# Transformer block with latent attention, gated convolution and feed-forward, two sequences

A Trainium2 kernel in Tile, and a series of changes to it. Each change is traced through the code, then its result is given.

The kernel handles two sequences of 512 and 256 tokens as six blocks of 128 rows: blocks 0 to 3 belong to the first sequence, blocks 4 and 5 to the second. TensorE multiplies `F32R` pairs of a high and a low part with three matmuls per product, ScalarE and VectorE make the pairs and evacuate PSUM, and GpSimd computes the small inverse roots. The loop over `units` runs attention while VectorE works through the convolution taps; its later steps and the tail normalise both branches, and `out_add` adds each projected half of 512 columns into the residual `x1[b]`. Weights for the convolution half of that projection lie in the single-slot `arena` regions `sa0` and `sa1`, which `conv_w` fills. The scheduler derives the data waits from the tiles' accesses, and a slot passes on only when all accessors of its tile are done.

## The inputs

The reference program's inputs, by name, type and shape:

~~~text
x_prompt: float32 [1, 512, 1024]
x_sample: float32 [1, 256, 1024]
norm1_g: float32 [1, 1024]
w_in: float32 [1, 1024, 1696]
q_norm_g: float32 [1, 384]
w_uq: float32 [1, 384, 768]
kv_norm_g: float32 [1, 256]
w_ukv: float32 [1, 256, 1024]
dw_w: float32 [1, 31, 512]
dw_b: float32 [1, 512]
conv_ln_g: float32 [1, 512]
conv_ln_b: float32 [1, 512]
attn_out_g: float32 [1, 512]
conv_out_g: float32 [1, 512]
w_out: float32 [1, 1024, 1024]
norm2_g: float32 [1, 1024]
w_gate: float32 [1, 1024, 2816]
w_up: float32 [1, 1024, 2816]
w_down: float32 [1, 2816, 1024]
final_g: float32 [1024]
~~~

## The kernel

This version passes the check below. Parts that the changes do not touch are left out, as marked.

~~~python
import math
from contextlib import ExitStack
import numpy as np
import concourse.bass as bass
import concourse.tile as tile
from concourse import mybir
from concourse.masks import make_identity
from concourse._compat import with_exitstack
F32 = mybir.dt.float32
F32R = mybir.dt.float32r
BF16 = mybir.dt.bfloat16
AF = mybir.ActivationFunctionType
ALU = mybir.AluOpType
AX = mybir.AxisListType
PSUM = bass.MemoryType.PSUM
D = 1024
S0, S1 = 512, 256
T = S0 + S1
NB = T // 128
H, DN, DR, DV = 8, 64, 32, 64
DQ = DN + DR
QL, KL = 384, 256
CC = 512
KW = 31
PAD = 15
FF = 2816
NF = FF // 128
EPS = 1e-6
SCALE = DQ ** -0.5
C_G1, C_QG, C_KG, C_DW, C_DB, C_LG, C_LB, C_OG, C_COS, C_SIN = 0, 8, 11, 13, 137, 141, 145, 149, 157, 253
C_N = 349
RATE = {"A": 0.6, "B": 1.4, "C": 0.5, "D": 1.0, "S": 1.0, "F": 1.2}
SAMPLE_RATE = 0.2
TAPW = 4
# ... lines 35 to 51 left out
):
    nc = tc.nc
    ACT, DVE, POOL, PE = nc.scalar, nc.vector, nc.gpsimd, nc.tensor
    def pool(name, bufs=1, side="left", space=None, reuse="pool"):
        if space is None:
            cm = tc.tile_pool(name=name, bufs=bufs, side=side, reuse_waits=reuse)
        else:
            cm = tc.tile_pool(name=name, bufs=bufs, space=space, side=side, reuse_waits=reuse)
        es = ExitStack()
        p = es.enter_context(cm)
        return p, es.close
    cpool = ctx.enter_context(tc.tile_pool(name="cpool", bufs=1))
    small = ctx.enter_context(tc.tile_pool(name="small", bufs=4))
    stg = ctx.enter_context(tc.tile_pool(name="stg", bufs=4))
    arena = ctx.enter_context(tc.tile_pool(name="arena", bufs=1))
    dram = ctx.enter_context(tc.tile_pool(name="dram", bufs=1, space=bass.MemoryType.DRAM))
    NSA = 4608
    uid = [0]
    def nm(s):
        uid[0] += 1
        return f"{s}_{uid[0]}"
    def region(tag, cols, dtype):
        return arena.tile([128, cols], dtype, tag=tag, name=nm(tag))
    ra_ = region("ra", 12288, F32R)
    sas = [region(f"sa{i}", NSA, F32R) for i in range(2)]
    def load(src, cols):
        t = stg.tile([128, 1024], F32, tag="st", name=nm("st"))
        nc.sync.dma_start(t[:, :cols], src)
        return t
    last_act = [None]
    def split(dst_hi, dst_lo, src, scale=None):
        if scale is None:
            last_act[0] = ACT.copy(dst_hi, src)
            DVE.tensor_sub(dst_lo, src, dst_hi.bitcast(F32))
        else:
            ACT.activation(dst_hi, src, AF.Copy, scale=scale)
            DVE.scalar_tensor_tensor(dst_lo, src, scale, dst_hi.bitcast(F32), ALU.mult, ALU.subtract)
    def wsplit(wp, src, cols, scales=None):
        t = load(src, cols)
        hi, lo = wp(cols), wp(cols)
        if scales is None:
            split(hi, lo, t[:, :cols])
        else:
            n = cols // len(scales)
            for i, sc in enumerate(scales):
                sl = slice(i * n, (i + 1) * n)
                split(hi[:, sl], lo[:, sl], t[:, sl], sc)
        return hi, lo
    ident = cpool.tile([128, 128], F32, name="ident")
    make_identity(nc, ident)
    ones = cpool.tile([128, 128], F32, name="ones")
    DVE.memset(ones, 1.0)
    mhalf = cpool.tile([128, 8], F32, name="mhalf")
    DVE.memset(mhalf, -0.5)
    g1 = cpool.tile([128, 8], F32, name="g1")
    nc.scalar.dma_start(g1, cst[:, C_G1 : C_G1 + 8])
    c = cpool.tile([128, C_N], F32, name="c")
    r1 = cpool.tile([128, NB], F32, name="r1")
    r1sq = cpool.tile([128, NB], F32, name="r1sq")
    rsum = cpool.tile([128, NB, H], F32, name="rsum")
    asum = cpool.tile([128, NB, H], F32, name="asum")
    ngmx = cpool.tile([128, NB, H], F32, name="ngmx")
    fq = cpool.tile([128, NB], F32, name="fq")
    fms = cpool.tile([128, 2 * NB], F32, name="fms")
    def rpow(ms, scale, n, tag):
        v = small.tile([128, n], F32, tag=tag + "v", name=nm("v"))
        POOL.tensor_scalar(v, ms, scale, EPS, ALU.mult, ALU.add)
        r = small.tile([128, n], F32, tag=tag + "r", name=nm("r"))
        POOL.tensor_tensor(r, v, mhalf[:, :n], op=ALU.pow)
        return r
    SEQ = ((0, S0), (S0, S1))
    SB = ((0, 4), (4, 2))
    def rtiles(parts=128):
        at = {(0, 0): 0, (0, 1): 4096, (1, 0): 8192, (1, 1): 10240}
        return [
            [
                ra_[:parts, at[s, w] : at[s, w] + 8 * SEQ[s][1]].rearrange("p (k n) -> p k n", k=8)
                for w in range(2)
            ]
            for s in range(2)
        ]
    def sa(off, cols):
        i = off // NSA
        return sas[i][:, off - i * NSA : off - i * NSA + cols]
# ... lines 136 to 140 left out
    def wab(cols=1024):
        i = wturn[0] % 12
        wturn[0] += 1
        if i < 8:
            return sa(i // 4 * NSA + i % 4 * 1024, cols)
        return wab2.tile([128, cols], F32R, tag="w", name=nm("w"))
# ... lines 147 to 149 left out
    acc = [[accp.tile([128, n], F32, tag=f"acc{s}{i}", name=f"acc{s}{i}") for i in range(4)] for s, (_, n) in enumerate(SEQ)]
    u = [
        [up.tile([128, n + 2 * PAD], F32, tag=f"u{s}", name=f"u{s}{i}", bufs=4) for i in range(4)]
# ... lines 153 to 159 left out
    def conv_chunk(i, j):
        return wsplit(wab, wconv[i, j], 1024)
    ss = small.tile([128, NB], F32, tag="ss", name="ss")
    xr = [xrp.tile([128, D], F32, tag="xr", name=nm("xr"), bufs=2) for _ in range(NB)]
# ... lines 164 to 166 left out
    slab = [
        [acc[s][k // 2] if k % 2 else u[s][k // 2][:, PAD : PAD + n] for s, (_, n) in enumerate(SEQ)]
        for k in range(8)
    ]
    t0 = stg.tile([128, 1024], F32, tag="st", name=nm("st"))
    for k in range(8):
# ... lines 173 to 177 left out
        for s, (o, n) in enumerate(SEQ):
            (nc.scalar if k == 0 else nc.sync).dma_start(slab[k][s], xT[:, k, o : o + n])
        if k == 5:
            nc.sync.dma_start(c, cst)
# ... lines 182 to 191 left out
    rb = ta.tile([128, T], F32, name="rb")
    def build_rb():
        v1 = small.tile([128, NB], F32, tag="v1", name="v1")
        DVE.tensor_scalar(v1, ss, 1.0, EPS, ALU.mult, ALU.add)
        POOL.tensor_tensor(r1, v1, mhalf[:, :NB], op=ALU.pow)
        DVE.tensor_mul(r1sq, r1, r1)
        pr = [psA.tile([128, 512], F32, tag="p", name=nm("prb")) for _ in range(2)]
        for b in range(NB):
            dg = ta.tile([128, 128], F32, tag="dg", name=nm("dg"), bufs=3)
            DVE.tensor_scalar_mul(dg, ident, r1[:, b : b + 1])
            PE.matmul(pr[b // 4][:, (b % 4) * 128 : (b % 4 + 1) * 128], ones, dg, start=True, stop=True)
        for s, (o, n) in enumerate(SEQ):
            ACT.activation(rb[:, o : o + n], pr[s][:, :n], AF.Copy, scale=0.5)
    def conv_taps(i, s):
        w = lambda j: c[:, C_DW + i * KW + j : C_DW + i * KW + j + 1]
        n = SEQ[s][1]
        a, us = acc[s][i], u[s][i]
        ACT.activation(a, us[:, :n], AF.Identity, bias=c[:, C_DB + i : C_DB + i + 1], scale=w(0))
        for j in range(1, KW):
            yield n / 512, lambda j=j: DVE.scalar_tensor_tensor(a, us[:, j : j + n], w(j), a, ALU.mult, ALU.add)
    taps = [[], []]
    def next_tap(s):
        while taps[s]:
            g = taps[s].pop(0)
            nxt = next(g, None)
            if nxt is not None:
                taps[s].insert(min(TAPW - 1, len(taps[s])), g)
                return nxt
        return None
    pace = {"rate": 0.0, "due": 0.0, "s": SAMPLE_RATE}
    def tap_some(t):
        pace["due"] += t * (pace["rate"] if taps[0] else pace["rate"] * pace["s"])
        while pace["due"] > 0:
            nxt = next_tap(0) or next_tap(1)
            if nxt is None:
                pace["due"] = 0.0
                return
            cost, issue = nxt
            pace["due"] -= cost
            issue()
    def tap_all(s):
        while True:
            nxt = next_tap(s)
            if nxt is None:
                return
            nxt[1]()
    def pinned(ins):
        if pin[0]:
            tc.keep_in_program_order(ins)
    pin = [False]
    def mm(out, lhsT, rhs, start, stop):
        pinned(PE.matmul(out, lhsT, rhs, start=start, stop=stop))
        n = rhs.shape[-1]
        tap_some(n / 2400 * (4 if rhs.dtype == F32 else 1))
    pcs = {}
    pace["rate"] = RATE["A"]
    def glu(i):
        for s, (o, n) in enumerate(SEQ):
            t1 = ta.tile([128, 512], F32, tag="t1", name=nm("t1"), bufs=2)
            t2 = ta.tile([128, 512], F32, tag="t2", name=nm("t2"), bufs=2)
            DVE.tensor_mul(t1[:, :n], pcs[i][1][s], rb[:, o : o + n])
            ACT.activation(t1[:, :n], t1[:, :n], AF.Tanh)
            DVE.tensor_mul(t2[:, :n], pcs[i][0][s], rb[:, o : o + n])
            DVE.scalar_tensor_tensor(
                u[s][i][:, PAD : PAD + n], t1[:, :n], 1.0, t2[:, :n], ALU.add, ALU.mult
            )
            taps[s].append(conv_taps(i, s))
    WTN = [960] * 4 + [768] * 2
    wt_ch = []
    def wt_load():
        j = len(wt_ch)
        wt_ch.append(wsplit(wab, wtm[:, j * 960 : j * 960 + WTN[j]], WTN[j]))
    for i in range(4):
        pp = [psA.tile([128, 512], F32, tag="p", name=nm("pc")) for _ in range(3)]
        ps = [[pp[0], pp[2][:, :256]], [pp[1], pp[2][:, 256:]]]
        for k in range(8):
            hi, lo = wc[i, k // 4]
            if i == 1 and k == 6:
                build_rb()
                glu(0)
            if 0 < i < 3 and k % 4 == 3:
                wc[i + 1, k // 4] = conv_chunk(i + 1, k // 4)
            if i == 3 and k in (1, 3, 5, 6, 7):
                wt_load()
            if i > 1 and k == 1:
                glu(i - 1)
            for ag in range(2):
                o = (k % 4) * 256 + ag * 128
                for wt, w in ((hi, 0), (hi, 1), (lo, 0)):
                    for s in range(2):
                        mm(
                            ps[ag][s], wt[:, o : o + 128], hT[s][w][:, k, :],
                            start=(k == 0 and wt is hi and w == 0 and (s == 0 or ag == 0)),
                            stop=(k == 7 and wt is lo and (s == 0 or ag == 1)),
                        )
        pcs[i] = ps
# ... lines 288 to 291 left out
    def ring(p):
        return lambda cols: p.tile([128, cols], F32R, tag="w", name=nm("w"))
# ... lines 294 to 296 left out
    def wkv_load():
        kk = len(wkv)
        wkv.append(wsplit(ring(wkvp), wukv[:, kk, :], 1024, [c[:, C_KG + kk : C_KG + kk + 1]]))
    cq = [[cTp.tile([128, 3, n], F32R, name=f"cq{s}{w}") for w in range(2)] for s, (_, n) in enumerate(SEQ)]
    ck = [[cTp.tile([128, 2, n], F32R, name=f"ck{s}{w}") for w in range(2)] for s, (_, n) in enumerate(SEQ)]
    krope = cTp.tile([128, NB, DQ], F32, name="krope")
    POOL.memset(krope[:, :, :DN], 0.0)
    def rope(dst, src, b, n, tp):
        cs = c[:, None, C_COS + b * 16 : C_COS + (b + 1) * 16].to_broadcast([128, 2 * n, 16])
        sn = c[:, None, C_SIN + b * 16 : C_SIN + (b + 1) * 16].to_broadcast([128, 2 * n, 16])
        if tp is None:
            t_ = stg.tile([128, 1024], F32, tag="st", name=nm("st"))
# ... lines 309 to 312 left out
        else:
            tcs = tp.tile([128, n, 2, 16], F32, tag=f"rc{n}", name=nm("rc"), bufs=2)
            tsn = tp.tile([128, n, 2, 16], F32, tag=f"rs{n}", name=nm("rs"), bufs=2)
# ... lines 316 to 324 left out
    def loc(b):
        s = b // 4
        return s, slice((b % 4) * 128, (b % 4 + 1) * 128)
    def tm_mm(b, hook=None):
        pq = psA.tile([128, 512], F32, tag="p", name=nm("pq"))
        pt = psA.tile([128, 512], F32, tag="p", name=nm("pt"))
        s, bs = loc(b)
        for k in range(8):
            if k == 1 and hook:
                hook()
            jq, oq = cqw[k]
            jt, ot = tlw[k]
            for x, w in ((0, 0), (0, 1), (1, 0)):
                st, sp = (k == 0 and x == 0 and w == 0), (k == 7 and x == 1)
                ht = hT[s][x][:, k, bs]
                mm(pq[:, :QL], ht, wt_ch[jq][w][:, oq : oq + QL], start=st, stop=sp)
                mm(pt[:, :288], ht, wt_ch[jt][w][:, ot : ot + 288], start=st, stop=sp)
        ms = small.tile([128, 2], F32, tag="ms", name=nm("ms"))
        scr = tb_.tile([128, QL], BF16, tag="scr", name=nm("scr"), bufs=1)
        zq = tb_.tile([128, QL], F32, tag="zq", name=nm("zq"), bufs=2)
        zk = tb_.tile([128, KL], F32, tag="zk", name=nm("zk"), bufs=2)
        kr = tb_.tile([128, DR], F32, tag="kr", name=nm("kr"), bufs=2)
# ... lines 347 to 351 left out
        fk = small.tile([128, 1], F32, tag="fk", name=nm("fk"))
# ... lines 353 to 357 left out
    def tm_tr(b):
        zq, zk = zs.pop(b)
        s, bs = loc(b)
        p1 = psA.tile([128, 512], F32, tag="p", name=nm("ptq"))
        p2 = psA.tile([128, 512], F32, tag="p", name=nm("ptk"))
        for k in range(2):
            PE.transpose(p2[:, k * 128 : (k + 1) * 128], zk[:, k * 128 : (k + 1) * 128], ident)
        for k in range(3):
            PE.transpose(p1[:, k * 128 : (k + 1) * 128], zq[:, k * 128 : (k + 1) * 128], ident)
        split(ck[s][0][:, :, bs], ck[s][1][:, :, bs], p2[:, :256].rearrange("p (k n) -> p k n", k=2))
        split(cq[s][0][:, :, bs], cq[s][1][:, :, bs], p1[:, :384].rearrange("p (k n) -> p k n", k=3))
    for b in range(NB):
        tm_mm(b, (lambda: glu(3)) if b == 0 else None)
        if b == 0:
            ta_close()
# ... lines 373 to 379 left out
    def kr_up(s):
        b0, nb = SB[s]
        n = SEQ[s][1]
        pk = psA.tile([128, 512], F32, tag="p", name=nm("pkr"))
        for b in range(nb):
            PE.transpose(pk[:DQ, b * 128 : (b + 1) * 128], krope[:, b0 + b, :], ident)
        kh, kl = kT[s][0][DN:DQ], kT[s][1][DN:DQ]
        ACT.copy(kh[:, 0, :], pk[DN:DQ, :n])
        DVE.tensor_sub(kl[:, 0, :], pk[DN:DQ, :n], kh[:, 0, :].bitcast(F32))
    def kr_copy(s, h):
        if h < H:
            for t in kT[s]:
                ACT.copy(t[DN:DQ, h, :], t[DN:DQ, 0, :].bitcast(F32))
    def q_up(b):
        s, bs = loc(b)
        pp = [psA.tile([128, 512], F32, tag="p", name=nm("pqu")) for _ in range(2)]
        for kk in range(3):
            for x, w in ((0, 0), (0, 1), (1, 0)):
                for n in range(2):
                    mm(
                        pp[n][:, :384], cq[s][x][:, kk, bs], wq[kk][w][:, n * 384 : (n + 1) * 384],
                        start=(kk == 0 and x == 0 and w == 0), stop=(kk == 2 and x == 1),
                    )
        for n in range(2):
# ... lines 404 to 406 left out
    def q_rope(b):
        qr = qt[b].rearrange("p (h d) -> p h d", h=H)[:, :, DN:]
        rope(qr, qr, b, H, None)
    def v_up(b):
        s, bs = loc(b)
        pv = psA.tile([128, 512], F32, tag="p", name=nm("pv"))
        for kk in range(2):
            for x, w in ((0, 0), (0, 1), (1, 0)):
                mm(
                    pv, ck[s][x][:, kk, bs], wkv[kk][w][:, 512:1024],
                    start=(kk == 0 and x == 0 and w == 0), stop=(kk == 1 and x == 1),
                )
        ACT.copy(vt[b], pv)
    def k_up(p, s):
        n = SEQ[s][1]
        pp = psA.tile([128, 512], F32, tag="p", name=nm("pku"))
        for kk in range(2):
            for w, x in ((0, 0), (0, 1), (1, 0)):
                mm(
                    pp[:, :n], wkv[kk][w][:, p * 128 : (p + 1) * 128], ck[s][x][:, kk, :],
                    start=(kk == 0 and w == 0 and x == 0), stop=(kk == 1 and w == 1),
                )
        hd = [(kT[s][0][:DN, 2 * p + j, :], kT[s][1][:DN, 2 * p + j, :], pp[j * DN : (j + 1) * DN, :n]) for j in range(2)]
# ... lines 430 to 438 left out
    def wqt(cols):
        qturn[0] += 1
        return sa(4608 + (qturn[0] - 1) * 768, cols)
    vt = [vp.tile([128, H * DV], F32, tag=f"v{b}", name=f"vt{b}") for b in range(NB)]
# ... lines 443 to 471 left out
    TAGS = {
# ... lines 473 to 478 left out
    def pst(kind, name):
        ch = TAGS[kind]
        p, tag, bufs = ch[turn[kind] % len(ch)]
        turn[kind] += 1
        return p.tile([128, 512], F32, tag=tag, name=nm(name), bufs=bufs)
    attnT = [atp.tile([128, 4, n], F32, name=f"attnT{s}") for s, (_, n) in enumerate(SEQ)]
    rc = cpool.tile([128, NB], F32, name="rc")
    ra = cpool.tile([128, NB], F32, name="ra")
    def acc_cols(s, i, b=None):
        return acc[s][i] if b is None else acc[s][i][:, b * 128 : (b + 1) * 128]
    cz = {}
    def conv_ln(b):
        s = b // 4
        pt = pst("l", "pcl")
        for i in range(4):
            pinned(PE.transpose(pt[:, i * 128 : (i + 1) * 128], acc_cols(s, i, b % 4), ident))
        bst = small.tile([128, 6], F32, tag="bst", name=nm("bst"))
        mv = small.tile([128, 2], F32, tag="mv", name=nm("mv"))
        DVE.bn_stats(bst, pt)
        DVE.bn_aggr(mv, bst)
        rs = rpow(mv[:, 1:2], 1.0, 1, "ln")
        nmr = small.tile([128, 1], F32, tag="nmr", name=nm("nmr"))
        POOL.tensor_scalar(nmr, mv[:, 0:1], rs, -1.0, ALU.mult, ALU.mult)
        z = up.tile([128, CC], F32, tag="u0", name=nm("z"), bufs=4)
        ACT.activation(z, pt, AF.Identity, bias=nmr, scale=rs)
        cz[b] = z
    prcs = {}
    def conv_act1(s, i):
        b0, nb = SB[s]
        n = SEQ[s][1]
        pt = pst("l", "pca")
        for b in range(nb):
            pinned(PE.transpose(pt[:, b * 128 : (b + 1) * 128], cz[b0 + b][:, i * 128 : (i + 1) * 128], ident))
        if s == 0:
            yt = tmp.tile([128, 512], F32, tag="th", name=nm("yt"), bufs=3)
            th = tmp.tile([128, 512], F32, tag="th", name=nm("th"), bufs=3)
        else:
            h = slice(i % 2 * 256, i % 2 * 256 + 256)
            if i == 0:
                prcs["y"] = tmp.tile([128, 512], F32, tag="th", name=nm("yt"), bufs=3)
            if i % 2 == 0:
                prcs["h"] = tmp.tile([128, 512], F32, tag="th", name=nm("th"), bufs=3)
            yt, th = prcs["y"][:, h], prcs["h"][:, h]
        g, bb = c[:, C_LG + i : C_LG + i + 1], c[:, C_LB + i : C_LB + i + 1]
        ACT.activation(yt[:, :n], pt[:, :n], AF.Identity, bias=bb, scale=g)
        ACT.activation(th[:, :n], yt[:, :n], AF.Tanh, scale=0.5)
        d = acc_cols(s, i)
        DVE.scalar_tensor_tensor(d, th[:, :n], 1.0, yt[:, :n], ALU.add, ALU.mult)
        ACT.activation(th[:, :n], d, AF.Square, scale=0.5 * CC ** -0.5)
        prcs[s, i] = th
    def conv_act2(s, i):
        b0, nb = SB[s]
        if i == 0:
            prcs[s] = pst("o", "prc")
        pr, th = prcs[s], prcs.pop((s, i))
        for b in range(nb):
            mm(
                pr[:, 2 * b : 2 * b + 2], th[:, b * 128 : (b + 1) * 128], ones[:, :2],
                start=(i == 0 and b == 0), stop=(i == 3 and b == nb - 1),
            )
        if i < 3:
            return
        v = small.tile([128, 4], F32, tag="rcv", name=nm("rcv"))
        DVE.tensor_scalar(
            v[:, :nb], pr[:, : 2 * nb].rearrange("p (b two) -> p b two", two=2)[:, :, 0],
            1.0, EPS, ALU.mult, ALU.add,
        )
        bs = slice(b0, b0 + nb)
        POOL.tensor_tensor(rc[:, bs], v[:, :nb], mhalf[:, :nb], op=ALU.pow)
        POOL.tensor_scalar(rc[:, bs], rc[:, bs], 0.5, None, ALU.mult)
    zat = {}
    def attn_norm(b):
        attn_norm1(b)
        attn_norm2(b)
    def attn_norm1(b):
        s, bs = loc(b)
        pt = pst("l", "pan")
        for i in range(4):
            pinned(PE.transpose(pt[:, i * 128 : (i + 1) * 128], attnT[s][:, i, bs], ident))
        zat[b] = z = up.tile([128, CC], F32, tag="u0", name=nm("z"), bufs=4)
        DVE.tensor_mul(
            z.rearrange("p (h d) -> p h d", h=H),
            pt.rearrange("p (h d) -> p h d", h=H),
            rsum[:, b, :].unsqueeze(2).to_broadcast([128, H, DV]),
        )
    def attn_norm2(b):
        s, bs = loc(b)
        z = zat.pop(b)
        p2 = pst("l", "pcb")
        for i in range(4):
            pinned(PE.transpose(p2[:, i * 128 : (i + 1) * 128], z[:, i * 128 : (i + 1) * 128], ident))
        split(mT[s][0][:, :4, bs], mT[s][1][:, :4, bs], p2.rearrange("p (k n) -> p k n", k=4))
        ms = small.tile([128, 1], F32, tag="cms", name=nm("cms"))
        th = tmp.tile([128, CC], F32, tag="th", name=nm("th"), bufs=3)
        ACT.activation(th, z, AF.Square, scale=CC ** -0.5, accum_out=ms)
        v = small.tile([128, 1], F32, tag="crv", name=nm("v"))
        POOL.tensor_scalar(v, ms, 1.0, EPS, ALU.mult, ALU.add)
        POOL.tensor_tensor(ra[:, b : b + 1], v, mhalf[:, :1], op=ALU.pow)
    sas[1] = region("sa1", NSA, F32)
    PT_ = [sa(NSA + i * 512, 512) for i in (8,)]
    PT_ += [dp.tile([128, 512], F32, tag=f"PT{i}", name=f"PT{i}") for i in range(7)]
    ptile = [0]
    def pt_tile():
        ptile[0] += 1
        return PT_[(ptile[0] - 1) % 8]
# ... lines 584 to 586 left out
    def st_q(un):
        s, hs = units[un]
        b0, nb = SB[s]
        pt = pst("t", "ptq")
        for j, h in enumerate(hs):
            for b in range(nb):
                o = (j * nb + b) * 128
                PE.transpose(pt[:DQ, o : o + 128], qt[b0 + b][:, h * DQ : (h + 1) * DQ], ident)
        qh = dp.tile([DQ, 512], F32R, tag="qh", name=nm("qh"), bufs=2)
        ql = dp.tile([DQ, 512], F32R, tag="ql", name=nm("ql"), bufs=2)
        split(qh, ql, pt[:DQ, :])
        qTs[un] = qh, ql
    def st_s(un):
        s, hs = units[un]
        b0, nb = SB[s]
        n = SEQ[s][1]
        m = len(hs)
        qh, ql = qTs.pop(un)
        Ps[un] = []
        for b in range(nb):
            ps = pst("s", "pss")
            P = sa(NSA + (pturn[0] % 8) * 512, 512)
            pturn[0] += 1
            for j, h in enumerate(hs):
                q_ = slice((j * nb + b) * 128, (j * nb + b + 1) * 128)
                js = slice(j * n, (j + 1) * n)
                kh, kl = kT[s][0][:, h, :], kT[s][1][:, h, :]
                mm(ps[:, js], qh[:, q_], kh, start=True, stop=False)
                mm(ps[:, js], qh[:, q_], kl, start=False, stop=False)
                mm(ps[:, js], ql[:, q_], kh, start=False, stop=True)
            mx = ngmx[:, b0 + b, hs[0] : hs[0] + m]
            DVE.tensor_reduce(mx, ps.rearrange("p (j n) -> p j n", j=m), AX.X, ALU.max, negate=True)
            for j, h in enumerate(hs):
                js = slice(j * n, (j + 1) * n)
                ACT.activation(
                    P[:, js], ps[:, js], AF.Exp,
                    bias=ngmx[:, b0 + b, h : h + 1], accum_out=asum[:, b0 + b, h : h + 1],
                )
            Ps[un].append(P)
    def st_t(un):
        s, hs = units[un]
        nb = SB[s][1]
        n = SEQ[s][1]
        P = Ps.pop(un)
        PTs[un] = []
        for kt in range(nb):
            pt = pst("t", "ptp")
            for j in range(len(hs)):
                for b in range(nb):
                    o = (j * nb + b) * 128
                    PE.transpose(pt[:, o : o + 128], P[b][:, j * n + kt * 128 : j * n + (kt + 1) * 128], ident)
            PT = pt_tile()
            ACT.copy(PT, pt)
            PTs[un].append(PT)
    def st_v(un):
        s, hs = units[un]
        b0, nb = SB[s]
        n = SEQ[s][1]
        p = hs[-1] // 2
        po = pst("o", "po")
        for kt in range(nb):
            for j in range(2):
                h = 2 * p + j
                PT = PTs[un - 1 + j][kt] if s == 0 else PTs[un][kt][:, j * n : (j + 1) * n]
                mm(
                    po[j * DV : (j + 1) * DV, :n], vt[b0 + kt][:, h * DV : (h + 1) * DV], PT,
                    start=(kt == 0), stop=(kt == nb - 1),
                )
        ACT.copy(attnT[s][:, p, :], po[:, :n])
    def unit_step(i):
# ... lines 657 to 663 left out
        if i >= 1:
# ... lines 665 to 668 left out
            if hs[-1] == H - 1:
                bs = slice(SB[s][0], SB[s][0] + SB[s][1])
                DVE.reciprocal(rsum[:, bs, :], asum[:, bs, :])
    x1 = {}
    xall = xp.tile([128, NB * D], F32, name="xall")
    def load_x(b):
        x1[b] = xall[:, b * D : (b + 1) * D]
        nc.sync.dma_start(x1[b], xtok[b * 128 : (b + 1) * 128, :])
    def mtiles(off):
        return [
            [
                ra_[:, off[s] + w * 4 * n : off[s] + (w + 1) * 4 * n].rearrange("p (k n) -> p k n", k=4)
                for w in range(2)
            ]
            for s, (_, n) in enumerate(SEQ)
        ]
    mT = mtiles((0, 4096))
    cvT = mtiles((8192, 6144))
    def conv_split(s):
        for k in range(4):
            split(cvT[s][0][:, k, :], cvT[s][1][:, k, :], acc[s][k])
    def og(k):
        return c[:, C_OG + k : C_OG + k + 1]
    def conv_w(o):
        sas[o] = region(f"sa{o}", NSA, F32R)
        at = iter([o * 4608 + i * 1024 for i in range(4)])
        return [wsplit(lambda cols: sa(next(at), cols), wout[o, kp], 1024, [og(2 * kp), og(2 * kp + 1)]) for kp in (2, 3)]
    def out_mm(p, b, t, w):
        s, bs = loc(b)
        for k in range(4):
            wk = w(k)
            for x, y_ in ((0, 0), (0, 1), (1, 0)):
                mm(p, t[s][x][:, k, bs], wk[y_], start=(k == 0 and x == 0 and y_ == 0), stop=(k == 3 and x == 1))
    def out_add(p, b, o, f):
        xs = x1[b][:, o * 512 : (o + 1) * 512]
        DVE.scalar_tensor_tensor(xs, p, f[:, b : b + 1], xs, ALU.mult, ALU.add)
    def out_conv(b, o, wc_, p):
        def w(k):
            return [t[:, (k % 2) * 512 : (k % 2 + 1) * 512] for t in wc_[k // 2]]
        out_mm(p, b, cvT, w)
        out_add(p, b, o, rc)
    def oc(b, o):
        out_conv(b, o, wc1 if o else wc0, pst("s", "pe"))
    st_q(0)
    for i in range(len(units) + 1):
        unit_step(i)
        if i < 3:
            pin[0] = True
            for b in (2 * i, 2 * i + 1) if i < 2 else ():
                q_rope(b)
            pin[0] = False
        if i == LN0:
            tap_all(0)
            pace["s"] = 1.0
            pin[0] = True
            conv_ln(0)
            conv_ln(1)
            pin[0] = False
        elif i == LN0 + 1:
            conv_ln(2)
            conv_ln(3)
        elif i == LN0 + 2:
            for k in range(4):
                conv_act1(0, k)
                conv_act2(0, k)
            for b in range(NB):
                load_x(b)
        elif i == LN0 + 4:
            attn_norm(4)
            attn_norm(5)
            conv_split(0)
        elif i == LN0 + 7:
            wc0 = conv_w(0)
    oc(0, 0)
    oc(1, 0)
    wc1 = conv_w(1)
    pin[0] = True
    TAGS["l"] += TAGS["t"]
    TAGS["s"].append(TAGS["o"][0])
    attn_norm1(0)
    attn_norm1(1)
    oc(2, 0)
    attn_norm2(0)
    attn_norm2(1)
    attn_norm1(2)
    attn_norm1(3)
    oc(3, 0)
    attn_norm2(2)
    attn_norm2(3)
    TAGS["s"].pop()
    oc(0, 1)
    tap_all(1)
    oc(1, 1)
    conv_ln(4)
    conv_ln(5)
    oc(2, 1)
    for k in range(4):
        conv_act1(1, k)
    oc(3, 1)
    for k in range(4):
        conv_act2(1, k)
    conv_split(1)
    psX_close()
    psD_close()
    ps8, ps8_close = pool("ps8", space=PSUM, reuse="tile")
    def in_turn(tiles):
        at = [0]
        def take(*_):
            at[0] += 1
            return tiles[(at[0] - 1) % len(tiles)]
        return take
    bank = in_turn([ps8.tile([128, 512], F32, tag=f"g{i}", name=f"bank{i}") for i in range(8)])
    for b in (4, 5):
        out_conv(b, 0, wc0, bank("pe"))
        out_conv(b, 1, wc1, bank("pe"))
    dp_close()
    tmp_close()
    at_close()
    u_close()
    acc_close()
    rawp, raw_close = pool("rawp", reuse="tile")
    wp2, wp2_close = pool("wp2", side="right", reuse="tile")
    et, et_close = pool("et", side="right", reuse="tile")
    g2 = et.tile([128, D], F32, tag="g2", name="g2")
    nc.sync.dma_start(g2, rows[0:1, :].to_broadcast([128, D]))
    HT = 384
    def blk(t, i):
        return t[:, i * 1536 : (i + 1) * 1536].rearrange("p (k n) -> p k n", k=4)
    wxp, wx_close = pool("wxp", reuse="tile")
    wring = in_turn([wp2.tile([128, 512], F32R, tag=f"w{i}", name=f"wr{i}") for i in range(16)])
    vring = in_turn(vt)
    sring = in_turn([stg.tile([128, 1024], F32, tag="st", name=f"sr{i}") for i in range(4)])
    def w2(cols=512):
        return wring()[:, :cols]
    def v_tile(cols=512):
        return vring()[:, :cols]
    def load_t(src, cols):
        t = sring()
        nc.sync.dma_start(t[:, :cols], src)
        return t
    raw = [[rawp.tile([128, 4, HT], F32, tag=f"b{i}{j}", name=f"b{i}{j}") for j in range(2)] for i in range(2)]
# ... lines 810 to 812 left out
    x1d = [dram.tile([128, D], F32, name=f"x1d{b}") for b in range(NB)]
    def attn_w(o):
        ws = []
        for kp in range(2):
            t = load_t(wout[o, kp], 1024)
            for i in range(2):
                hi, lo = w2(), w2()
                split(hi, lo, t[:, i * 512 : (i + 1) * 512], og(2 * kp + i))
                ws.append((hi, lo))
        return ws
    def out_attn(b, o, w):
        p = bank("pa")
        out_mm(p, b, mT, lambda k: w[k])
        out_add(p, b, o, ra)
    sqs = {}
    def x1_norm(b):
        ms = small.tile([128, 2], F32, tag="nms", name=nm("nms"))
        halves = [slice(q * 512, (q + 1) * 512) for q in range(2)]
        sqs[b] = sq = [v_tile() for q in range(2)]
        for q in range(2):
            junk = et.tile([128, 512], BF16, tag="jk", name=nm("jk"))
# ... lines 834 to 836 left out
        v = small.tile([128, 1], F32, tag="nmv", name=nm("nmv"))
        POOL.tensor_scalar(v, ms[:, 0:1], ms[:, 1:2], EPS, ALU.add, ALU.add)
        r = small.tile([128, 1], F32, tag="nmr2", name=nm("nmr2"))
# ... lines 840 to 842 left out
    def x1_turn(b):
        th, bs = b // 3, slice((b % 3) * 128, (b % 3 + 1) * 128)
        sq = sqs.pop(b)
        for q in range(2):
            pt = bank("pft")
            for k in range(4):
                pinned(PE.transpose(pt[:, k * 128 : (k + 1) * 128], sq[q][:, k * 128 : (k + 1) * 128], ident))
            src = pt.rearrange("p (k n) -> p k n", k=4)
            ACT.copy(raw[q][th][:, :, bs], src)
            if (q, th) in parts:
                h, l = parts[q, th]
                split(h[:, :, bs], l[:, :, bs], src)
    def t_blocks(i):
        bs = slice(i * 128, (i + 1) * 128)
        return bs, [raw[q][h][:, :, bs] for q, h in ((0, 0), (0, 1), (1, 0), (1, 1))]
    def t_sums(i):
        bs, (b11, b12, b21, b22) = t_blocks(i)
        t = v_tile().rearrange("p (k n) -> p k n", k=4)
        DVE.tensor_sub(t, b22, b12)
        split(T3[0][:, :, bs], T3[1][:, :, bs], t)
        DVE.tensor_sub(b12, b11, b12)
        split(T1[0][:, :, bs], T1[1][:, :, bs], b12)
        DVE.scalar_tensor_tensor(b22, b12, -1.0, b22, ALU.mult, ALU.subtract)
        DVE.tensor_add(b21, b22, b21)
    def t_split2(i):
        bs, (b11, b12, b21, b22) = t_blocks(i)
        split(T2[0][:, :, bs], T2[1][:, :, bs], b22)
        split(T4[0][:, :, bs], T4[1][:, :, bs], b21)
    x_pair = in_turn([xall[:, i * 768 : (i + 1) * 768].rearrange("p (t n) -> p t n", t=2) for i in range(8)])
    def wpair(src):
        hi, lo = w2(), w2()
        split(hi, lo, src)
        return hi, lo
    def prod(w, t, name):
        p = bank(name)[:, :HT]
        for k in range(4):
            ks = slice(k * 128, (k + 1) * 128)
            for i, j in ((0, 0), (0, 1), (1, 0)):
                mm(
                    p, w[i][:, ks], t[j][:, k, :],
                    start=(k == 0 and i == 0 and j == 0), stop=(k == 3 and i == 1),
                )
        return p
    KA, KB = slice(0, 512), slice(512, 1024)
    units_g = {}
    def g_m1(f, g, w=None):
        units_g[f] = A = x_pair()
        ACT.copy(A[:, 0, :], prod(w or wpair(g[:, KA]), B11, "m1"))
    def g_m2(f, g, w=None):
        m1, c11 = units_g[f][:, 0, :], units_g[f][:, 1, :]
        DVE.tensor_add(c11, prod(w or wpair(g[:, KB]), B21, "m2"), m1)
        ACT.activation(c11, c11, AF.Silu)
        if f < NFILL:
            nc.sync.dma_start(filld[f], units_g[f])
    def g_rest(f, g, u, m2):
        A = units_g[f]
        if f < NFILL:
            A = x_pair()
# ... lines 901 to 912 left out
        if f == 0:
            p5 = prod(wpair(s1), T1, "p5")
            p7 = prod(wpair(s3), T3, "p7")
            DVE.tensor_add(v2, prod(wpair(s2), T2, "p6"), m1)
        else:
            DVE.tensor_add(v2, prod(wpair(s2), T2, "p6"), m1)
            p5 = prod(wpair(s1), T1, "p5")
# ... lines 920 to 929 left out
        if f < NP:
# ... lines 931 to 934 left out
            nc.sync.dma_start(sumd[2][f], v2)
        else:
            i = f - NP
            a12, a22 = act1[:, i, 0, :], act1[:, i, 1, :]
# ... lines 939 to 947 left out
    NP = NF // 2
    NFILL = 8
    filld = [dram.tile([128, 2, HT], F32, name=f"filld{f}") for f in range(NFILL)]
    sumd = [[dram.tile([128, HT], F32, name=f"sumd{i}_{f}") for f in range(NP)] for i in range(4)]
    actd = [dram.tile([128, 2, HT], F32, name=f"actd{f}") for f in range(NP)]
    wa = [attn_w(o) for o in range(2)]
    wx = [wxp.tile([128, 512], F32R, name=f"wx{i}") for i in range(2)]
    def both(b):
        for o in range(2):
            out_attn(b, o, wa[o])
        x1_norm(b)
# ... lines 959 to 967 left out
    def gs_load(f):
        if f < NFILL:
            gs[f] = load_t(wgu[f, 0], 1024)
    def prep(f):
        if f < NFILL:
            gw[f] = [wpair(gs[f][:, ks]) for ks in (KA, KB)]
# ... lines 974 to 984 left out
    prep(1)
    behind = {0: lambda: t_sums(2), 1: lambda: t_sums(0), 2: lambda: t_split2(1), 3: lambda: t_split2(2), 4: lambda: t_split2(0)}
    for f in range(NFILL):
        gs_load(f + 3)
# ... lines 989 to 1000 left out
    act1 = kp_.tile([128, NP, 2, HT], F32, name="act1")
# ... lines 1002 to 1011 left out
    NQ = (NP + 1) // 2
    ADD, SUB = ALU.add, ALU.subtract
    def w_load(i, j, q):
        n = min(2, NP - 2 * q)
        t = sring().rearrange("p (f c) -> p f c", f=2)
        src = wdn[i * NP + 2 * q : i * NP + 2 * q + n, :, j * 512 : (j + 1) * 512]
        nc.sync.dma_start(t[:, :n, :], src.rearrange("f p c -> p f c"))
        return t
    def a_load(q, srcs, a=None):
        if a is None:
            a = aring()
        for f, i in pairs(q):
            nc.sync.dma_start(a[:, i, :], srcs[f])
        return a
    def pairs(q):
        return [(f, f - 2 * q) for f in range(2 * q, min(2 * q + 2, NP))]
    def h_mm(p, f, b, al, wl):
        for x, y_ in ((0, 0), (0, 1), (1, 0)):
            mm(
                p, al[x][:, b * 128 : (b + 1) * 128], wl[y_],
                start=(f == 0 and x == 0 and y_ == 0), stop=(f == NP - 1 and x == 1),
            )
    def h_one(ps, f, a, w):
        al = [w2(HT) for _ in range(2)]
        split(al[0], al[1], a)
        wl = wpair(w)
        for b in range(3):
            h_mm(ps[b], f, b, al, wl)
    def x_half(b, o):
        return x1[b][:, o * 512 : (o + 1) * 512]
    def h_add1(p, b, o, op=ADD):
        xs = x_half(b, o)
        DVE.tensor_tensor(xs, xs, p, op=op)
    def h_adds(ps, th, o, op=ADD):
        return [lambda b=b: h_add1(ps[b], 3 * th + b, o, op) for b in range(3)]
    def m_adds(ps):
        return [lambda b=b: DVE.tensor_add(ms_[b], ps[b], ms_[b]) for b in range(3)]
    def fins(th, o):
        return [lambda b=b: fin_half(b, o) for b in range(3 * th, 3 * th + 3)]
    def banks(name):
        return [bank(name) for _ in range(3)]
    def fin_half(b, o):
        xs = x_half(b, o)
        ACT.activation(junk_, xs, AF.Square, scale=1.0 / 32.0, accum_out=fms[:, 2 * b + o : 2 * b + o + 1])
        DVE.tensor_mul(xs, xs, fg[o])
        if o:
            fin_eps(b)
    fme = {}
    def fin_eps(b):
        fme[b] = small.tile([128, 1], F32, tag="fme", name=nm("fme"), bufs=NB)
        POOL.tensor_scalar(fme[b], fms[:, 2 * b + 1 : 2 * b + 2], 1.0, EPS, ALU.mult, ALU.add)
    def finish(b, last=None):
        r = small.tile([128, 1], F32, tag="fmr", name=nm("fmr"))
        v = small.tile([128, 1], F32, tag="fmv", name=nm("fmv"))
# ... lines 1066 to 1077 left out
        for o in range(2):
            xs = x_half(b, o)
            if o:
                DVE.tensor_scalar_mul(xs, xs, r)
            else:
                ACT.activation(xs, xs, AF.Copy, scale=r)
            nc.sync.dma_start(y[b * 128 : (b + 1) * 128, o * 512 : (o + 1) * 512], xs)
    NS = 2
# ... lines 1086 to 1095 left out
    for q in range(NQ):
        a = first[q][0] if q < NS else rest[q - NS]
        for f, i in pairs(q):
            h_one(ps, f, a[:, i, :], first[q][1][:, i, :] if q < NS else tw[f])
        if q == NS:
            for b in range(NB):
# ... lines 1102 to 1104 left out
    def m1_copy(ps):
        for b in range(3):
            ACT.copy(ms_[b], ps[b])
    m1_out = [lambda ps=ps: m1_copy(ps)] + h_adds(ms_, 0, 0)
    def product(name, row, sums, combine, out):
        ps = banks(name)
        for q in range(NQ):
            w = w_load(*row, q)
            a = a_load(q, sums) if sums else None
            for f, i in pairs(q):
                h_one(ps, f, a[:, i, :] if sums else act1[:, f, 1, :], combine(q, f, i, w[:, i, :]))
                if f >= 3:
                    for step in out[2 * f - 6 : 2 * f - 4]:
                        step()
        return ps
    def t1(q, f, i, w):
        if q < NS:
            if i == 0:
                first[q] = w_load(0, 0, q)
            DVE.tensor_sub(tw[f], first[q][:, i, :], w)
        else:
            DVE.tensor_sub(tw[f], tw[f], w)
        return tw[f]
    def t2(q, f, i, w):
        DVE.scalar_tensor_tensor(tw[f], tw[f], -1.0, w, ALU.mult, SUB)
        return tw[f]
    def t3(q, f, i, w):
        DVE.scalar_tensor_tensor(w, tw[f], -1.0, w, ALU.mult, SUB)
        return w
    def t4(q, f, i, w):
        DVE.tensor_add(w, tw[f], w)
        return w
    ps = product("p5", (0, 1), sumd[0], t1, m1_out)
    ps = product("p6", (1, 1), sumd[1], t2, h_adds(ps, 0, 1) + h_adds(ps, 1, 1))
    ps = product("p3", (1, 1), sumd[3], lambda q, f, i, w: w, m_adds(ps) + h_adds(ms_, 0, 1))
    ps = product("p7", (0, 0), sumd[2], t3, h_adds(ps, 0, 1) + fins(0, 1))
    ps = product("p4", (1, 0), None, t4, m_adds(ps) + h_adds(ms_, 1, 1) + fins(1, 1) + h_adds(ms_, 1, 0))
# ... lines 1142 to 1146 left out
    for q in range(NQ):
        w = w_load(1, 0, q)
        for f, i in pairs(q):
# ... lines 1150 to 1152 left out
            with tc.issue_after(behind_p4):
                split(wl[f][0], wl[f][1], w[:, i, :])
    pm = [bank("hd") for _ in range(4)]
    for f in range(NP):
        for b in range(2):
# ... lines 1158 to 1162 left out
    lms = small.tile([128, 1], F32, tag="lms", name="lms")
    for h in range(2):
# ... lines 1165 to 1174 left out
        ACT.activation(
            junk_[:, :256], xs, AF.Square, scale=1.0 / 32.0, accum_out=lms if h else fms[:, 4:5]
        )
        if h == 0:
# ... lines 1179 to 1241 left out
_NAMES = ["xT", "xtok", "wconv", "wtm", "wuq", "wukv", "wout", "wgu", "wdn", "cst", "rows"]
def kernel(**inputs):
# ... lines 1244 to 1247 left out
    args = [
        nc.dram_tensor(n, arrays[n].shape, mybir.dt.from_np(arrays[n].dtype), kind="ExternalInput").ap()
        for n in _NAMES
    ]
    out = nc.dram_tensor("y", (T, D), F32, kind="ExternalOutput").ap()
# ... lines 1253 to 1258 left out
~~~

## The check

Each version is built for the chip and then run in the instruction-level simulator with its race detector on. The run must end, and the outputs must be finite and agree with the reference within bounds. A version can fail by a data race (a PSUM bank conflict among them), a semaphore race, a deadlock, NaN or inf, wrong values, a read of memory that it has not written, or a refusal by the build. The simulator fills memory that was never written with NaN and refuses most reads of bytes that still belong to an earlier tile. Tile gives a tile its slot at its first write; tiles of one tag take their slots in the order in which the code first writes them, while other ready work may be reordered; a deadlock over slots is found when the kernel is built.

## Change 1, to the kernel above

This one passes the check and is taken as given; some later changes start from it.

~~~diff
--- before.py
+++ after.py
@@ -702,10 +702,10 @@
     def out_add(p, b, o, f):
         xs = x1[b][:, o * 512 : (o + 1) * 512]
         DVE.scalar_tensor_tensor(xs, p, f[:, b : b + 1], xs, ALU.mult, ALU.add)
+    def conv_k(wc_):
+        return lambda k: [t[:, (k % 2) * 512 : (k % 2 + 1) * 512] for t in wc_[k // 2]]
     def out_conv(b, o, wc_, p):
-        def w(k):
-            return [t[:, (k % 2) * 512 : (k % 2 + 1) * 512] for t in wc_[k // 2]]
-        out_mm(p, b, cvT, w)
+        out_mm(p, b, cvT, conv_k(wc_))
         out_add(p, b, o, rc)
     def oc(b, o):
         out_conv(b, o, wc1 if o else wc0, pst("s", "pe"))
~~~

## Change 2, on top of change 1

~~~diff
--- before.py
+++ after.py
@@ -525,19 +525,18 @@
         d = acc_cols(s, i)
         DVE.scalar_tensor_tensor(d, th[:, :n], 1.0, yt[:, :n], ALU.add, ALU.mult)
         ACT.activation(th[:, :n], d, AF.Square, scale=0.5 * CC ** -0.5)
-        prcs[s, i] = th
+        if i == 0:
+            prcs[s, 0] = th
+        else:
+            sq0 = prcs[s, 0][:, :n]
+            DVE.tensor_add(sq0, sq0, th[:, :n])
     def conv_act2(s, i):
-        b0, nb = SB[s]
-        if i == 0:
-            prcs[s] = pst("o", "prc")
-        pr, th = prcs[s], prcs.pop((s, i))
-        for b in range(nb):
-            mm(
-                pr[:, 2 * b : 2 * b + 2], th[:, b * 128 : (b + 1) * 128], ones[:, :2],
-                start=(i == 0 and b == 0), stop=(i == 3 and b == nb - 1),
-            )
         if i < 3:
             return
+        b0, nb = SB[s]
+        pr, th = pst("o", "prc"), prcs.pop((s, 0))
+        for b in range(nb):
+            mm(pr[:, 2 * b : 2 * b + 2], th[:, b * 128 : (b + 1) * 128], ones[:, :2], start=(b == 0), stop=(b == nb - 1))
         v = small.tile([128, 4], F32, tag="rcv", name=nm("rcv"))
         DVE.tensor_scalar(
             v[:, :nb], pr[:, : 2 * nb].rearrange("p (b two) -> p b two", two=2)[:, :, 0],
@@ -741,12 +740,12 @@
             wc0 = conv_w(0)
     oc(0, 0)
     oc(1, 0)
-    wc1 = conv_w(1)
     pin[0] = True
     TAGS["l"] += TAGS["t"]
     TAGS["s"].append(TAGS["o"][0])
     attn_norm1(0)
     attn_norm1(1)
+    wc1 = conv_w(1)
     oc(2, 0)
     attn_norm2(0)
     attn_norm2(1)
@@ -778,9 +777,8 @@
             return tiles[(at[0] - 1) % len(tiles)]
         return take
     bank = in_turn([ps8.tile([128, 512], F32, tag=f"g{i}", name=f"bank{i}") for i in range(8)])
-    for b in (4, 5):
-        out_conv(b, 0, wc0, bank("pe"))
-        out_conv(b, 1, wc1, bank("pe"))
+    out_conv(5, 0, wc0, bank("pe"))
+    out_conv(5, 1, wc1, bank("pe"))
     dp_close()
     tmp_close()
     at_close()
~~~

The change sums the conv squares into `prcs[s, 0]` before one matmul group in `conv_act2`, moves `wc1 = conv_w(1)` after two `attn_norm1` calls, and replaces the final loop over blocks 4 and 5 with calls for block 5. Two things are to be checked: whether the three `th` slots suffice while `prcs[s, 0]` is held, and whether every block's `x1` receives both `out_conv` halves.

For sequence 0 each `conv_act1` makes a new `yt` and `th` of tag "th", which has `bufs=3`. `prcs[0, 0]` keeps one slot until the matmuls at `i == 3`. Each other `yt` is last read by `DVE.scalar_tensor_tensor(d, ...)` and each other `th` by `DVE.tensor_add(sq0, sq0, th[:, :n])`, both issued before the next pair is written, so two slots carry the pairs. Sequence 1 makes three tiles in all: one `prcs["y"]` and two `prcs["h"]`. The slots suffice. The moved `wc1 = conv_w(1)` still precedes its first reader, `oc(0, 1)`.

The convolution product enters `x1` through `out_add(p, b, o, rc)` inside `out_conv`. The `oc` calls in the tail name blocks 0 to 3 with both halves, eight calls. The deleted loop `for b in (4, 5):` made four more; its replacement makes two, both for block 5. Ten calls serve twelve halves.

`x1[4]` was loaded by `load_x(4)`, so it holds finite numbers, but both halves lack the convolution term. `loc(4)` is rows 0 to 127 of sequence 1, and those rows come out wrong.

Verdict: it gives wrong values.

Result: the version gave wrong values.

~~~text
output 0 (1, 512, 1024): relative error 7.189e-06 (under 2e-2 is asked for); farthest at (0, 365, 570): -24.543367385864258 for -24.540019989013672
output 1 (1, 256, 1024): relative error 6.813e-01 (under 2e-2 is asked for); farthest at (0, 77, 58): 60.251502990722656 for -87.4593505859375
~~~

## Change 3, on top of change 1

~~~diff
--- before.py
+++ after.py
@@ -525,19 +525,18 @@
         d = acc_cols(s, i)
         DVE.scalar_tensor_tensor(d, th[:, :n], 1.0, yt[:, :n], ALU.add, ALU.mult)
         ACT.activation(th[:, :n], d, AF.Square, scale=0.5 * CC ** -0.5)
-        prcs[s, i] = th
+        if i == 0:
+            prcs[s, 0] = th
+        else:
+            sq0 = prcs[s, 0][:, :n]
+            DVE.tensor_add(sq0, sq0, th[:, :n])
     def conv_act2(s, i):
-        b0, nb = SB[s]
-        if i == 0:
-            prcs[s] = pst("o", "prc")
-        pr, th = prcs[s], prcs.pop((s, i))
-        for b in range(nb):
-            mm(
-                pr[:, 2 * b : 2 * b + 2], th[:, b * 128 : (b + 1) * 128], ones[:, :2],
-                start=(i == 0 and b == 0), stop=(i == 3 and b == nb - 1),
-            )
         if i < 3:
             return
+        b0, nb = SB[s]
+        pr, th = pst("o", "prc"), prcs.pop((s, 0))
+        for b in range(nb):
+            mm(pr[:, 2 * b : 2 * b + 2], th[:, b * 128 : (b + 1) * 128], ones[:, :2], start=(b == 0), stop=(b == nb - 1))
         v = small.tile([128, 4], F32, tag="rcv", name=nm("rcv"))
         DVE.tensor_scalar(
             v[:, :nb], pr[:, : 2 * nb].rearrange("p (b two) -> p b two", two=2)[:, :, 0],
@@ -741,33 +740,37 @@
             wc0 = conv_w(0)
     oc(0, 0)
     oc(1, 0)
-    wc1 = conv_w(1)
     pin[0] = True
     TAGS["l"] += TAGS["t"]
     TAGS["s"].append(TAGS["o"][0])
     attn_norm1(0)
     attn_norm1(1)
+    wc1 = conv_w(1)
     oc(2, 0)
     attn_norm2(0)
     attn_norm2(1)
+    oc(3, 0)
+    tap_all(1)
+    TAGS["s"].pop()
+    oc(0, 1)
+    conv_ln(4)
+    conv_ln(5)
+    oc(1, 1)
     attn_norm1(2)
     attn_norm1(3)
-    oc(3, 0)
+    for k in range(4):
+        conv_act1(1, k)
+    oc(2, 1)
     attn_norm2(2)
     attn_norm2(3)
-    TAGS["s"].pop()
-    oc(0, 1)
-    tap_all(1)
-    oc(1, 1)
-    conv_ln(4)
-    conv_ln(5)
-    oc(2, 1)
-    for k in range(4):
-        conv_act1(1, k)
     oc(3, 1)
+    conv_split(1)
+    p40 = pst("s", "pe")
+    out_mm(p40, 4, cvT, conv_k(wc0))
     for k in range(4):
         conv_act2(1, k)
-    conv_split(1)
+    out_add(p40, 4, 0, rc)
+    oc(4, 1)
     psX_close()
     psD_close()
     ps8, ps8_close = pool("ps8", space=PSUM, reuse="tile")
@@ -778,9 +781,8 @@
             return tiles[(at[0] - 1) % len(tiles)]
         return take
     bank = in_turn([ps8.tile([128, 512], F32, tag=f"g{i}", name=f"bank{i}") for i in range(8)])
-    for b in (4, 5):
-        out_conv(b, 0, wc0, bank("pe"))
-        out_conv(b, 1, wc1, bank("pe"))
+    out_conv(5, 0, wc0, bank("pe"))
+    out_conv(5, 1, wc1, bank("pe"))
     dp_close()
     tmp_close()
     at_close()
~~~

The change sums the conv squares into `prcs[s, 0]`, reorders the pinned tail around a later `conv_w(1)`, and moves block 4's `out_conv` work ahead of `psX_close`. Two things are to be checked: whether the `th` slots serve `attn_norm2(2)` and `attn_norm2(3)` while `prcs[1, 0]` awaits `conv_act2`, and whether `p40` keeps its bank until an `out_add` that follows the write of `rc`.

The four `conv_act1(1, k)` write three tiles of tag "th": `prcs["y"]`, and `prcs["h"]` at `i` 0 and 2. `prcs["y"]` is last read by the `DVE.scalar_tensor_tensor(d, ...)` of `i == 3`, the second `prcs["h"]` by that trip's `DVE.tensor_add`. Only `prcs[1, 0]` stays, so two of three slots pass to the `th` of `attn_norm2(2)` and `attn_norm2(3)`. Tag "u0" has `bufs=4` and during these calls holds exactly `cz[4]`, `cz[5]`, `zat[2]` and `zat[3]`.

`out_mm(p40, 4, cvT, conv_k(wc0))` reads `cvT[1]`, which `conv_split(1)` has just written, and needs no `rc`. `conv_act2` takes `pr` from `pst("o", "prc")`; the "o" entry lent to `TAGS["s"]` was popped before `p40` was made. The bank of `p40` is released only after its last accessor, `out_add(p40, 4, 0, rc)`. That line follows the write of `rc[:, bs]` with `bs` equal to `slice(4, 6)`, so its read of `rc[:, 4:5]` waits for that write. `oc(4, 1)` follows too, and the two calls for block 5 complete twelve halves.

Verdict: it passes the check.

Result: the version passed the check.

## Change 4, to the kernel above

~~~diff
--- before.py
+++ after.py
@@ -525,19 +525,18 @@
         d = acc_cols(s, i)
         DVE.scalar_tensor_tensor(d, th[:, :n], 1.0, yt[:, :n], ALU.add, ALU.mult)
         ACT.activation(th[:, :n], d, AF.Square, scale=0.5 * CC ** -0.5)
-        prcs[s, i] = th
+        if i == 0:
+            prcs[s, 0] = th
+        else:
+            sq0 = prcs[s, 0][:, :n]
+            DVE.tensor_add(sq0, sq0, th[:, :n])
     def conv_act2(s, i):
-        b0, nb = SB[s]
-        if i == 0:
-            prcs[s] = pst("o", "prc")
-        pr, th = prcs[s], prcs.pop((s, i))
-        for b in range(nb):
-            mm(
-                pr[:, 2 * b : 2 * b + 2], th[:, b * 128 : (b + 1) * 128], ones[:, :2],
-                start=(i == 0 and b == 0), stop=(i == 3 and b == nb - 1),
-            )
         if i < 3:
             return
+        b0, nb = SB[s]
+        pr, th = pst("o", "prc"), prcs.pop((s, 0))
+        for b in range(nb):
+            mm(pr[:, 2 * b : 2 * b + 2], th[:, b * 128 : (b + 1) * 128], ones[:, :2], start=(b == 0), stop=(b == nb - 1))
         v = small.tile([128, 4], F32, tag="rcv", name=nm("rcv"))
         DVE.tensor_scalar(
             v[:, :nb], pr[:, : 2 * nb].rearrange("p (b two) -> p b two", two=2)[:, :, 0],
~~~

The change adds each later square in `conv_act1` into the first one, `prcs[s, 0]`, and has `conv_act2` run one matmul group over that sum at `i == 3`. Two things are to be checked: whether `prcs[s, 0]` holds all four squares for both sequences when the matmuls read it, and whether the `th` tag's three slots let later tiles be written while `prcs[s, 0]` stays live.

At `i == 0` the square's tile becomes `prcs[s, 0]`; at `i` 1, 2 and 3 `DVE.tensor_add(sq0, sq0, th[:, :n])` adds to it. `conv_act2` returns for `i < 3`, and at `i == 3` it follows `conv_act1(s, 3)` for both sequences. In sequence 1 the squares lie in separate 256-column halves of two `prcs["h"]` tiles, so none is overwritten before it is added. All four are in the sum. Each block then needs one matmul into its own two columns. With `start=(b == 0)` the first clears the bank's bits, and, as the Trainium skill's page "PSUM — Partial Sum Buffer" states, the later ones overwrite where the bit is clear.

Tag "th" has `bufs=3`. In sequence 0 `prcs[0, 0]` holds one slot. The `yt` of a trip ends with `DVE.scalar_tensor_tensor(d, ...)` and its `th` with the add, both issued before the next trip's pair, so the other two slots serve trips 1 to 3. Sequence 1 makes one `prcs["y"]` and two `prcs["h"]`, three tiles for three slots, and no later tile of the tag follows.

Verdict: it passes the check.

Result: the version passed the check.
